# A change to a kernel

A Trainium2 kernel in Tile. Each change is traced through the code before it is run; then its result is given, and at the end why.

## The inputs

From the reference program:

~~~python
D_MODEL = 1024
BATCH = 1
SEQ = 1024
DEPTH = 2
N_EVEN = (DEPTH + 1) // 2
N_ODD = DEPTH // 2
ALPHA = (2 * DEPTH) ** 0.25
BETA = (8 * DEPTH) ** -0.25
LN_EPS = 1e-5
SC_WIDTH = D_MODEL
SC_KERNEL = 3
SSM_INNER = D_MODEL
SSM_HEADDIM = 64
SSM_HEADS = SSM_INNER // SSM_HEADDIM
SSM_GROUPS = 2
SSM_STATE = 128
SSM_CONV = 4
SSM_CHUNK = 128
SSM_XBC = SSM_INNER + 2 * SSM_GROUPS * SSM_STATE
MIX0_IN = 3 * SC_WIDTH + SSM_INNER + SSM_XBC + SSM_HEADS
MIX0_OUT = SC_WIDTH + SSM_INNER
FOX_HEADS = 16
FOX_HEADDIM = D_MODEL // FOX_HEADS
FOX_WIDTH = FOX_HEADS * FOX_HEADDIM
FOX_IN = 3 * FOX_WIDTH + FOX_HEADS
FOX_BLOCK = 128
D_FF = 2816
FFN_KERNEL = 3
kernel_name = 'hybrid_sconv_ssd_fox_deepnorm'
~~~

The reference program's inputs, by name, type and shape:

~~~text
x: float32 [1, 1024, 1024]
sc_ssm_w_in: float32 [1, 1024, 5648]
sc_conv_w: float32 [1, 3, 1024]
ssm_conv_w: float32 [1, 4, 1536]
ssm_conv_b: float32 [1, 1536]
ssm_dt_bias: float32 [1, 16]
ssm_a_log: float32 [1, 16]
ssm_d: float32 [1, 16]
ssm_norm_g: float32 [1, 1024]
sc_ssm_w_out: float32 [1, 2048, 1024]
fox_w_in: float32 [1, 1024, 3088]
fox_b_f: float32 [1, 16]
fox_w_out: float32 [1, 1024, 1024]
ffn_w_up: float32 [2, 1024, 5632]
ffn_conv_w: float32 [2, 3, 5632]
ffn_conv_b: float32 [2, 5632]
ffn_w_down: float32 [2, 2816, 1024]
ln_mix_g: float32 [2, 1024]
ln_mix_b: float32 [2, 1024]
ln_ffn_g: float32 [2, 1024]
ln_ffn_b: float32 [2, 1024]
~~~

## The kernel

This version passes the check below. Parts that the changes do not touch are left out, as marked.

~~~python
import math
from contextlib import ExitStack
from itertools import chain
import concourse.bass as bass
import concourse.tile as tile
from concourse import mybir
from concourse._compat import with_exitstack
from concourse.masks import make_identity
F32 = mybir.dt.float32
F32R = mybir.dt.float32r
BF16 = mybir.dt.bfloat16
AF = mybir.ActivationFunctionType
# ... lines 13 to 15 left out
P = 128
L = 1024
D = 1024
NT = L // P
KD = D // P
NH = 16
DFF = 2816
NFF = DFF // P
ALPHA = 4.0 ** 0.25
EPS = 1e-5
MASKED = 1e38
LAG, VLAG = 2, 4
# ... lines 28 to 33 stand in the diff
        pool = lambda name, **k: ctx.enter_context(tc.tile_pool(name=name, **k))
        self.const = pool("const", bufs=1)
        self.xp = pool("xT", bufs=1)
        self.wp = pool("w", bufs=1)
        self.ps = pool("ps", bufs=1, space=PSUM)
        self.mm_next, self.after = 0, []
        self.low_engine = self.nc.vector
        self.dr = pool("dr", bufs=1, space=DRAM)
        self.small = pool("small", bufs=4)
        self.consts()
    def mm_ps(self):
        n, self.mm_next = self.mm_next, (self.mm_next + 1) % 3
        return self.ps.tile([P, L], F32, tag=f"mm{n}", name="mm")
    def sm_ps(self):
        return self.ps.tile([P, 512], F32, tag="sm", name="sm", bufs=2)
    def consts(self):
        nc, c, io = self.nc, self.const, self.io
        self.ident = c.tile([P, P], F32, name="ident")
        make_identity(nc, self.ident)
# ... lines 53 to 60 left out
    def params(self):
        nc, c, io = self.nc, self.const, self.io
        def load(name, shape, src):
# ... lines 64 to 66 left out
        self.ffn_cw = load("ffn_cw", [P, 2, 44, 3], io["ffn_conv_w"])
        self.ffn_cb = load("ffn_cb", [P, 2, 44], io["ffn_conv_b"])
# ... lines 69 to 77 left out
    def split(self, high, low, src, engine=None):
        self.nc.scalar.copy(high, src)
        (engine or self.nc.vector).tensor_sub(low, src, high.bitcast(F32))
    def raw(self, src):
        t = self.wp.tile([P, D], F32, tag="wraw", name="wraw", bufs=2)
        self.nc.sync.dma_start(t, src)
        return t
    def weight(self, src, into=None):
        h, l = into or [self.wp.tile([P, D], F32R, tag=t, name=t, bufs=2) for t in ("wh", "wl")]
        self.split(h, l, self.raw(src), self.low_engine)
        return h, l
    def pair(self, pool, tag, bufs):
        return [pool.tile([P, D], F32R, tag=tag + x, name=tag + x, bufs=bufs) for x in "hl"]
    def new_xT(self):
        self.xh = self.xp.tile([P, KD, L], F32R, tag="xh", name="xh")
        self.xl = self.xp.tile([P, KD, L], F32R, tag="xl", name="xl")
        self.fresh = 2
    def project(self, *srcs):
        nc = self.nc
        ws = [src if isinstance(src, (tuple, list)) else self.weight(src) for src in srcs]
        ps = [self.mm_ps() for _ in srcs]
        steps = [(half, k, t, n) for k in range(KD) for t in range(len(srcs)) for n in range(3) for half in range(2)]
        if self.fresh > 0:
            self.fresh -= len(srcs)
            steps.sort(key=lambda s: s[0])
        for half, k, t, n in steps:
            if half:
                while self.after:
                    self.after.pop(0)()
            h, l = ws[t]
            w, x = ((h, self.xh), (h, self.xl), (l, self.xh))[n]
            hs = slice(half * 512, half * 512 + 512)
            nc.tensor.matmul(ps[t][:, hs], lhsT=w[:, k * P:(k + 1) * P], rhs=x[:, k, hs],
                             start=(k == 0 and n == 0), stop=(k == KD - 1 and n == 2))
        return ps if len(srcs) > 1 else ps[0]
    def conv(self, out, ps, w, bias=None):
        nc = self.nc
        K = w.shape[-1]
        if bias is None:
            nc.scalar.activation(out, ps, AF.Copy, scale=w[:, K - 1:K])
        else:
            nc.scalar.activation(out, ps, AF.Identity, scale=w[:, K - 1:K], bias=bias)
# ... lines 120 to 129 stand in the diff
            for js in (range(n - late), range(n - late, n)):
                for i in block:
                    for j in js:
                        (yh, yl), (wh, wl) = ys[j], ws[j]
                        for m, (y, w) in enumerate(((yh, wh), (yh, wl), (yl, wh))):
                            for hs in (slice(0, 512), slice(512, D)):
                                nc.tensor.matmul(ps[i][:, hs], lhsT=y[:, i * P:(i + 1) * P], rhs=w[:, hs],
                                                 start=(j == 0 and m == 0), stop=(j == n - 1 and m == 2))
            while len(after) > XLAG - 1:
                after.pop(0)()
            after += [then for then in [evac(i, ps[i]) for i in block] if then]
    def log1p_exp_neg_abs(self, x, tmp):
        nc, V = self.nc, self.nc.vector
# ... lines 143 to 150 left out
        for c in (15, 13, 11, 9, 7, 5, 3):
            V.scalar_tensor_tensor(out=p, in0=p, scalar=1.0 / c, in1=z, op0=ALU.add, op1=ALU.mult)
        V.scalar_tensor_tensor(out=p, in0=p, scalar=1.0, in1=d, op0=ALU.add, op1=ALU.mult)
        return p
    def inv_sqrt(self, out, var, n):
        v = self.small.tile([P, n], F32, tag="isq", name="isq")
        self.nc.vector.tensor_scalar_add(v, var, EPS)
        self.nc.gpsimd.tensor_tensor(out, v, self.nhalf[:, :n], op=ALU.pow)
    def thin_weight(self, src, into):
        nc = self.nc
        raw = self.wp.tile([P, KD, P], F32, tag="wraw", name="wraw", bufs=2)
        nc.gpsimd.memset(raw, 0.0)
        nc.sync.dma_start(raw[:, :, :NH], src)
        self.split(*into, raw.rearrange("p k c -> p (k c)"))
        return into
    def token_major_16(self, ps, t):
        nc = self.nc
        nc.scalar.copy(t[:NH], ps[:NH])
        tp = self.sm_ps()
        for i in range(NT):
            nc.tensor.transpose(tp[:, i * NH:(i + 1) * NH], t[:NH, i * P:(i + 1) * P], self.ident[:NH, :NH])
        return tp
    def ln_params(self, pool, g, b, tag=None):
        t = [pool.tile([P, D], F32, name=n, **(dict(tag=tag, bufs=2) if tag else {})) for n in ("lng", "lnb")]
        for x, src in zip(t, (g, b)):
            self.nc.sync.dma_start(x, src.broadcast_to([P, D]))
        return t
    def layer_norm(self, r, ps, rsum, lg, lb, spare=None):
        nc, V = self.nc, self.nc.vector
        t = lambda name: self.small.tile([P, 1], F32, tag=name, name=name)
        nm, sq, rs = t("nm"), t("sq"), t("rs")
        V.tensor_scalar_mul(nm, rsum, -1.0 / D)
        squares, y = (ps, r) if spare is None else (spare, ps)
        nc.scalar.activation(squares, r, AF.Square, bias=nm, accum_out=sq)
        V.scalar_tensor_tensor(out=y, in0=r, scalar=nm, in1=lg, op0=ALU.add, op1=ALU.mult)
        V.tensor_scalar(sq, sq, 1.0 / D, EPS, op0=ALU.mult, op1=ALU.add)
        nc.gpsimd.tensor_tensor(rs, sq, self.nhalf[:, :1], op=ALU.pow)
        V.scalar_tensor_tensor(out=r, in0=y, scalar=rs, in1=lb, op0=ALU.mult, op1=ALU.add)
    def to_xT(self, i, r):
        nc = self.nc
        ts = slice(i * P, (i + 1) * P)
        for q in range(2):
            ps = self.sm_ps()
            for k in range(4):
                nc.tensor.transpose(ps[:, k * P:(k + 1) * P], r[:, (4 * q + k) * P:(4 * q + k + 1) * P], self.ident)
            ks = slice(4 * q, 4 * q + 4)
            self.split(self.xh[:, ks, ts], self.xl[:, ks, ts], ps.rearrange("p (k t) -> p k t", k=4))
    def ffn(self, layer, r, last):
        nc, tc, io = self.nc, self.tc, self.io
        xh, xl = self.xh, self.xl
        with tc.tile_pool(name=f"ffn{layer}", bufs=1) as fp:
            lg, lb = self.ln_params(fp, io["ln_ffn_g"][layer], io["ln_ffn_b"][layer])
            rsum = self.small.tile([P, NT], F32, tag="rsum", name="rsum", bufs=1)
            def up(j):
# ... lines 205 to 207 left out
                for c in (j, NFF + j):
                    ps = begun.pop(0) if begun else self.project(io["ffn_w_up"][layer, c])
                    a = fp.tile([P, L], F32, tag="ug", name="ug", bufs=4)
                    self.conv(a, ps, self.ffn_cw[:, layer, c], self.ffn_cb[:, layer, c:c + 1])
                    t.append(a)
                u, g = t
                nc.scalar.activation(g, g, AF.Silu)
                nc.vector.tensor_mul(u, u, g)
                h, l = self.pair(fp, "y", 4)
                self.split(h, l, u)
                return h, l
            spare = fp.tile([P, D], BF16, name="spare")
            ys = []
            groups = [range(g, g + 2) for g in range(0, NFF - 4, 2)] + [range(NFF - 4, NFF)]
            for group in groups:
                first, final = group[0] == 0, group[-1] == NFF - 1
                while len(ys) < min(group[-1] + 2, NFF):
                    ys.append(up(len(ys)))
                ws = []
                for n, j in enumerate(group):
                    into = self.pair(fp, "w", 3) if n < 3 else \
                        [fp.tile([P, D], F32R, tag="ug", name="w" + x, bufs=4) for x in "hl"]
                    ws.append(self.weight(io["ffn_w_down"][layer, j], into))
                if final and not last:
                    self.new_xT()
                def evac(i, ps):
                    nc.vector.scalar_tensor_tensor(out=r[i], in0=r[i], scalar=ALPHA if first else 1.0, in1=ps,
                                                   op0=ALU.mult, op1=ALU.add,
                                                   **({"accum_out": rsum[:, i:i + 1]} if final else {}))
                    if final:
                        self.layer_norm(r[i], ps, rsum[:, i:i + 1], lg, lb, spare if i > 4 else None)
                        if last:
                            nc.sync.dma_start(io["out"][i * P:(i + 1) * P, :], r[i])
# ... lines 241 to 246 stand in the diff
        win = io["sc_ssm_w_in"]
        self.new_xT()
        self.fresh = 0
        first = []
        for k in range(KD):
            if k < 2:
                first.append(self.weight(win[32 + k]))
            raw = self.rp.tile([P, L], F32, tag=f"r{k}", name="xraw")
            nc.sync.dma_start(raw, io["xT"][k])
            self.split(self.xh[:, k, :], self.xl[:, k, :], raw)
# ... lines 257 to 275 stand in the diff
                V.tensor_scalar_max(dtr, dtr, 0.0)
                V.scalar_tensor_tensor(out=dt, in0=lp, scalar=2.0, in1=dtr, op0=ALU.mult, op1=ALU.add)
                ea = self.small.tile([P, NH], F32, tag="ea", name="ea", bufs=1)
                nc.scalar.activation(ea, self.a_log, AF.Exp)
                V.scalar_tensor_tensor(out=chead(dta), in0=chead(dt), scalar=-1.0, in1=over_c(ea),
                                       op0=ALU.mult, op1=ALU.mult)
                aps = self.sm_ps()
                nc.tensor.matmul(aps[:, :P], lhsT=self.tri, rhs=dta, start=True, stop=True)
                acs, eacs, cd, dtd = sm("acs"), sm("eacs"), sm("cd"), sm("dtd")
                V.tensor_copy(acs, aps[:, :P])
                nc.scalar.activation(eacs, aps[:, :P], AF.Exp)
                tps = self.sm_ps()
                nc.tensor.matmul(tps[:, :P], lhsT=self.ones, rhs=dta, start=True, stop=True)
                nc.scalar.activation(cd, tps[:, :P], AF.Exp)
                V.tensor_sub(dtd, tps[:, :P], acs)
                nc.scalar.activation(dtd, dtd, AF.Exp)
                V.tensor_mul(dtd, dtd, dt)
                rps = self.sm_ps()
                nc.tensor.transpose(rps[:, :P], acs, self.ident)
# ... lines 295 to 314 stand in the diff
                        for c in range(4):
                            nc.tensor.transpose(tp[:, c * P:(c + 1) * P], a[:, (4 * q + c) * P:(4 * q + c + 1) * P], self.ident)
                        if j >= 8:
                            nc.scalar.copy(b[:, q * 512:q * 512 + 512], tp)
# ... lines 319 to 324 stand in the diff
                    gs = slice(g * 512, g * 512 + 512)
                    hs = slice(c * NH + g * 8, c * NH + g * 8 + 8)
# ... lines 327 to 333 stand in the diff
                                        acs[:, hs.start + h:hs.start + h + 1], 0.0, op0=ALU.subtract, op1=ALU.min)
# ... lines 335 to 351 stand in the diff
                    V.tensor_mul(heads(xc), heads(xc), self.d_skip[:, g * 8:g * 8 + 8].unsqueeze(2).broadcast_to([P, 8, 64]))
                    V.tensor_add(xc, xc, yps)
# ... lines 354 to 364 stand in the diff
                            V.tensor_mul(heads(S), heads(state[g]), per_head(cd, 64))
                            V.tensor_add(S, S, sps)
# ... lines 367 to 377 stand in the diff
                    nc.sync.dma_start(ya_d[j], q)
                    for g in range(2):
                        ssd(j, g)
            rstd = self.const.tile([P, 16], F32, name="rstd")
            def inv_rms(g, total):
                qps = self.sm_ps()
                for i in range(NT):
                    nc.tensor.matmul(qps[:, i:i + 1], lhsT=total[:, i * P:(i + 1) * P], rhs=self.ones[:, 0:1],
                                     start=True, stop=True)
                ms = self.small.tile([P, NT], F32, tag="ms", name="ms", bufs=1)
                V.tensor_scalar_mul(ms, qps[:, :NT], 1.0 / 512)
                self.inv_sqrt(rstd[:, g * NT:(g + 1) * NT], ms, NT)
            for j in range(8):
# ... lines 391 to 397 stand in the diff
                    hs = slice(q * 512, q * 512 + 512)
                    for c in range(4):
# ... lines 400 to 406 stand in the diff
                else:
                    V.tensor_add(total, total, sq)
# ... lines 409 to 424 stand in the diff
                        gcol = self.norm_g[:, j - 8:j - 7]
                        nc.scalar.activation(h, raw, AF.Copy, scale=gcol)
# ... lines 427 to 457 stand in the diff
            nc.sync.dma_start(x_d[i * P:(i + 1) * P, :], r_in[i])
        with tc.tile_pool(name="fox", bufs=1) as fp:
            scratch = [t[:, n * P:(n + 1) * P] for t in
                       [self.rp.tile([P, L], F32, tag=f"r{k}", name="scratch") for k in (6, 7)] for n in range(5)]
            tmp = scratch.pop
            mask = tmp()
            nc.gpsimd.memset(mask, 0.0)
# ... lines 465 to 469 left out
            V.tensor_copy(identr, self.ident)
            fps = self.token_major_16(self.project(self.thin_weight(io["fox_w_f"], [self.wp.tile([P, D], F32R, tag=t, name=t, bufs=2) for t in ("wh", "wl")])), self.rp.tile([P, L], F32, tag="r5", name="t16"))
            fl = tmp()
            chead = lambda a: a.rearrange("p (c h) -> p c h", h=NH)
            V.tensor_add(chead(fl), chead(fps[:, :P]), self.b_f.unsqueeze(1).broadcast_to([P, NT, NH]))
            lp = self.log1p_exp_neg_abs(fl, [tmp() for _ in range(4)])
            V.tensor_scalar_min(fl, fl, 0.0)
            lf = tmp()
            V.scalar_tensor_tensor(out=lf, in0=lp, scalar=-2.0, in1=fl, op0=ALU.mult, op1=ALU.add)
            cps = self.sm_ps()
            before = tmp()
            V.memset(before[:, :NH], 0.0)
            for i in range(NT - 1):
# ... lines 483 to 493 left out
            half = [slice(0, 512), slice(512, L)]
            sides = [(slice(0, 64), slice(64, P)), (slice(64, P), slice(0, 64))]
            tiles, done, early = {}, set(), []
            first, second, wide = [self.mm_ps() for _ in range(3)]
            places = [t[:, h] for h in half for t in (first, second)]
            def evacuations(pr, kind, n, ps):
# ... lines 500 to 508 left out
                if kind == "v":
# ... lines 510 to 516 left out
                    cs = slice(4 * n, 4 * n + 4)
# ... lines 518 to 534 left out
            def projections():
                work = [(pr, kind, base + pr) for pr in range(8) for kind, base in (("q", 0), ("k", 8), ("v", 16))]
                ready, pending = self.weight(win[work[0][2]]), iter(())
                for u, (pr, kind, _) in enumerate(work):
                    w, ready = ready, None
                    for n in range(2):
                        place = places.pop(0)
                        for m in range(KD * 3):
# ... lines 543 to 549 left out
                            if m == 0 and n == 0 and u + 1 < len(work):
                                ready = self.weight(win[work[u + 1][2]])
# ... lines 552 to 565 left out
            def scores(pr, e, i):
                q, kh, kl = [tiles[pr, kind][e] for kind in ("q", "kh", "kl")]
                n = (i + 1) * P
                ts = slice(i * P, n)
                if i == 0:
                    cb = bias[pr, e] = rotating("cb", [(self.rp, "r7"), (fp, "cb1")])
                    nc.sync.dma_start(cb, cum_d[2 * pr + e].rearrange("c t -> (c t)").unsqueeze(0).broadcast_to([P, L]))
                cb = bias[pr, e]
                parts = [slice(b, min(b + 512, n)) for b in range(0, n, 512)]
# ... lines 575 to 583 left out
                sm = self.small.tile([P, 1], F32, tag="sum", name="sum", bufs=8)
# ... lines 585 to 588 left out
            def weigh(pr, e, i):
# ... lines 590 to 595 left out
                for b in range(0, i + 1, 4):
# ... lines 597 to 601 left out
                    cs = slice(i % 2 * P, i % 2 * P + P)
                    self.split(pt[b // 2][:, :m, cs], pt[b // 2 + 1][:, :m, cs], tv)
                    yield 0.5 if i > 3 else 1.0
            def values(pr, e, g):
# ... lines 606 to 610 left out
                ops = self.sm_ps()
                for j in range(2 * g + 2):
                    cs = slice(P if j == 2 * g + 1 else 0, 256)
# ... lines 614 to 626 left out
            def output_projection():
                yh, yl = [self.xp.tile([P, KD, L], F32R, tag=t, name="y" + t) for t in ("xh", "xl")]
                ws = [early[0]]
# ... lines 630 to 635 left out
                for i in range(NT):
                    x = self.raw(x_d[i * P:(i + 1) * P, :])
                    for h in half:
                        place = places.pop(0)
# ... lines 640 to 649 left out
                    if i in rests:
                        j = rests[i]
                        y, w = lefts[j] = places_of(j)
                        for into, src in ((y, o_d[j]), (w, io["fox_w_out"][j])):
                            raw = self.rp.tile([P, L], F32, tag="r7", name="late")
# ... lines 655 to 658 left out
            def places_of(j):
                own = lambda tag, bufs: fp.tile([P, L], F32R, tag=tag, name="late", bufs=bufs)
                weights = lambda: [self.wp.tile([P, D], F32R, tag=t, name="late", bufs=2) for t in ("wh", "wl")]
# ... lines 662 to 672 left out
            steps = chain(projections(), output_projection())
# ... lines 674 to 679 left out
            for n in range(len(items) + VLAG):
                tasks, share = [], 0
                if n < len(items):
# ... lines 683 to 687 left out
                    tasks.append(scores(pr, e, i))
                if 0 <= n - LAG < len(items):
                    tasks.append(weigh(*items[n - LAG]))
                if n >= VLAG and items[n - VLAG][2] % 2:
                    pr, e, i = items[n - VLAG]
                    fill({(pr, "v", h) for h in range(1 + i // 4)})
                    tasks.append(values(pr, e, i // 2))
# ... lines 695 to 698 left out
            for _ in steps:
                pass
            self.weight(io["fox_w_out"][7], lefts[7][1])
            ys, ws = zip(*(lefts[j] for j in range(4, 8)))
            r = [self.rp.tile([P, D], F32, tag=f"r{i}", name=f"r{i}") for i in range(NT)]
            for i in range(NT):
                nc.sync.dma_start(r[i], x_d[i * P:(i + 1) * P, :])
            lg, lb = [fp.tile([P, D], F32, tag=t, name=t) for t in ("s2", "cb1")]
            nc.sync.dma_start(lg, io["ln_mix_g"][1].broadcast_to([P, D]))
            nc.sync.dma_start(lb, io["ln_mix_b"][1].broadcast_to([P, D]))
            rsum = self.small.tile([P, NT], F32, tag="rsum", name="rsum", bufs=1)
            self.new_xT()
            def evac(i, ps):
                V.scalar_tensor_tensor(out=r[i], in0=r[i], scalar=1.0, in1=ps, op0=ALU.mult, op1=ALU.add,
                                       accum_out=rsum[:, i:i + 1])
                self.layer_norm(r[i], ps, rsum[:, i:i + 1], lg, lb)
                return lambda: self.to_xT(i, r[i])
            self.down(ys, ws, evac, late=1)
# ... lines 717 to 724 stand in the diff
def trunk(ctx, tc, io):
    Net(ctx, tc, io).run()
def _inputs(a):
    import numpy as np
    c = np.ascontiguousarray
    cols = lambda w: c(w.reshape(8, P, -1, P).transpose(2, 1, 0, 3).reshape(-1, P, D))
    rows = lambda w: c(w.reshape(-1, P, w.shape[-1]))
    by_ch = lambda w: c(w.reshape(-1, w.shape[-1] // P, P).transpose(2, 1, 0))
    thin = lambda w: c(w.reshape(8, P, NH).transpose(1, 0, 2))
    x = a["x"][0]
    w0, w1 = a["sc_ssm_w_in"][0], a["fox_w_in"][0]
    return {
        "x": c(x),
        "xT": c(x.T.reshape(8, P, L)),
        "sc_ssm_w_in": cols(w0[:, :5632]),
        "sc_ssm_w_dt": thin(w0[:, 5632:]),
# ... lines 741 to 747 left out
        "sc_ssm_w_out": rows(a["sc_ssm_w_out"][0]),
        "fox_w_in": cols(w1[:, :3072]),
        "fox_w_f": thin(w1[:, 3072:]),
        "fox_b_f": c(a["fox_b_f"]),
        "fox_w_out": rows(a["fox_w_out"][0]),
        "ffn_w_up": c(np.stack([cols(w) for w in a["ffn_w_up"]])),
# ... lines 754 to 761 left out
def build(arrays):
    import concourse.bacc as bacc
    nc = bacc.Bacc("TRN2", target_bir_lowering=False, num_devices=1)
    io = {n: nc.dram_tensor(f"in_{n}", a.shape, mybir.dt.from_np(a.dtype), kind="ExternalInput").ap()
          for n, a in arrays.items()}
    io["out"] = nc.dram_tensor("out", (L, D), F32, kind="ExternalOutput").ap()
# ... lines 768 to 777 left out
~~~

## The check

Each version is built for the chip and then run in the instruction-level simulator with its race detector on. The run must end, and the outputs must be finite and agree with the reference within bounds. A version can fail by a data race, a semaphore race, a deadlock, NaN or inf, wrong values, a read of memory that it has not written, or a refusal by the build. The simulator fills memory that was never written with NaN and refuses most reads of bytes that still belong to an earlier tile. Tile gives a tile its slot at its first write; tiles of one tag take their slots in the order in which the code first writes them, while other ready work may be reordered; a deadlock over slots is found when the kernel is built. The race detector takes semaphore waits and drains, with what follows from them, as order. Queue order serves between TensorE's matmuls and transposes, except in the row-tile case below; on another engine it does not order a compute instruction's write after an earlier compute instruction's read, whatever the distance. It also counts as data races, when nothing orders them, two engines on one PSUM bank and 32-partition quadrant, reads included; two matmuls from different row tiles of one tiling mode into one bank and quadrant; and two Pool instructions in which different Q7 cores both read or both write the same 16 partitions, the cores being counted from each operand's start partition. A wait on an engine's compute instruction covers its earlier compute instructions. Most reads of SBUF or PSUM bytes last written under another tensor's name are refused, padding included.

## Change 1, to the kernel above

~~~diff
--- before.py
+++ after.py
@@ -28,6 +28,12 @@
 XLAG = 2
 LEAD = 12
 FILL, FILL7 = 36, 72
+class Ring:
+    def __init__(self, places):
+        self.places, self.n = list(places), -1
+    def __call__(self):
+        self.n += 1
+        return self.places[self.n % len(self.places)]
 class Net:
     def __init__(self, ctx, tc, io):
         self.ctx, self.tc, self.nc, self.io = ctx, tc, tc.nc, io
@@ -120,10 +126,93 @@
         for s in range(1, K):
             nc.vector.scalar_tensor_tensor(out=out[:, s:], in0=ps[:, :L - s], scalar=w[:, K - 1 - s:K - s],
                                            in1=out[:, s:], op0=ALU.mult, op1=ALU.add)
-    def down(self, ys, ws, evac, late=0):
+    def big(self, pool, n, name, dtype=F32):
+        return pool.tile([P, 2, L], dtype, tag=f"{pool.name}{n}", name=name)
+    def two(self, *a):
+        t = self.big(*a)
+        return [t[:, 0, :], t[:, 1, :]]
+    def new_combinations(self):
+        flat = [self.xp.tile([P, KD, L], F32R, tag=t, name=t).rearrange("p k l -> p (k l)") for t in ("xh", "xl")]
+        at = [f[:, n * 2048:(n + 1) * 2048] for f in flat for n in range(4)]
+        at += [self.big(self.xe, n, "xc", F32R).rearrange("p k l -> p (k l)") for n in range(6)]
+        at = [a.rearrange("p (k l) -> p k l", k=4) for a in at]
+        self.xc = [(at[2 * m], at[2 * m + 1]) for m in range(7)]
+    def to_xc(self, m, i, half):
+        ps = self.sm_ps()
+        for k in range(4):
+            self.nc.tensor.transpose(ps[:, k * P:(k + 1) * P], half[:, k * P:(k + 1) * P], self.ident)
+        ts = slice(i % 4 * P, i % 4 * P + P)
+        h, l = self.xc[m]
+        self.split(h[:, :, ts], l[:, :, ts], ps.rearrange("p (k t) -> p k t", k=4))
+    def combine(self, i, r):
+        a, b = r[i], r[i + 4]
+        lo, hi = slice(0, 512), slice(512, D)
+        G = self.nc.gpsimd
+        self.to_xc(2, i, b[:, hi])
+        G.tensor_tensor(a[:, lo], b[:, lo], a[:, lo], op=ALU.subtract)
+        self.to_xc(3, i, a[:, lo])
+        G.tensor_tensor(b[:, lo], b[:, hi], b[:, lo], op=ALU.subtract)
+        self.to_xc(5, i, b[:, lo])
+        G.tensor_tensor(b[:, hi], b[:, hi], a[:, lo], op=ALU.subtract)
+        self.to_xc(4, i, b[:, hi])
+        G.tensor_tensor(a[:, hi], a[:, hi], b[:, hi], op=ALU.subtract)
+        self.to_xc(6, i, a[:, hi])
+    def pair_weights(self, a, b, ops, sums):
+        G = self.nc.gpsimd
+        lo, hi = slice(0, 512), slice(512, D)
+        halves = lambda h, l: [(h[:, s], l[:, s]) for s in (lo, hi)]
+        ah, al = ops(), ops()
+        self.split(ah, al, a)
+        w = dict(zip(("a11", "a12"), halves(ah, al)))
+        s12, s34 = sums(), sums()
+        G.tensor_tensor(s12[:, lo], b[:, lo], b[:, hi], op=ALU.add)
+        G.tensor_tensor(s34[:, lo], a[:, lo], b[:, lo], op=ALU.subtract)
+        G.tensor_tensor(s12[:, hi], s12[:, lo], a[:, lo], op=ALU.subtract)
+        G.tensor_tensor(s34[:, hi], a[:, hi], s12[:, hi], op=ALU.subtract)
+        h, l = ops(), ops()
+        self.split(h, l, s12)
+        w.update(zip(("s1", "s2"), halves(h, l)))
+        bb = ops()
+        self.split(bb[:, lo], bb[:, hi], b[:, hi])
+        w["a22"] = bb[:, lo], bb[:, hi]
+        yield w
+        h, l = ops(), ops()
+        self.split(h, l, s34)
+        w.update(zip(("s3", "s4"), halves(h, l)))
+    def multiply(self, bank, w, m, more=False):
+        x = self.xc[m]
+        steps = [(k, n) for k in range(4) for n in range(3)]
+        for k, n in steps:
+            a, b = ((0, 0), (0, 1), (1, 0))[n]
+            self.nc.tensor.matmul(bank, lhsT=w[a][:, k * P:(k + 1) * P], rhs=x[b][:, k, :],
+                                  start=not more and (k, n) == steps[0], stop=(k, n) == steps[-1],
+                                  skip_group_check=True)
+    def pair_begin(self, w, c):
+        xy = self.mm_ps()
+        x, y = xy[:, :512], xy[:, 512:]
+        self.multiply(x, w["a11"], 0)
+        self.multiply(y, w["a12"], 1)
+        self.nc.scalar.copy(c[:, 0, :], x)
+        self.nc.vector.tensor_add(c[:, 0, :], c[:, 0, :], y)
+        return x
+    def pair_end(self, w, c, x):
+        nc, V = self.nc, self.nc.vector
+        zv = self.mm_ps()
+        z, v = zv[:, :512], zv[:, 512:]
+        self.multiply(z, w["s1"], 3)
+        nc.scalar.copy(c[:, 3, :], z)
+        self.multiply(v, w["s3"], 5)
+        V.tensor_add(c[:, 3, :], c[:, 3, :], v)
+        self.multiply(x, w["s2"], 4, more=True)
+        nc.scalar.copy(c[:, 1:3, :], x.unsqueeze(1).broadcast_to([P, 2, 512]))
+        V.tensor_add(c[:, 3, :], c[:, 3, :], x)
+        self.multiply(z, w["s4"], 2, more=True)
+        self.multiply(v, w["a22"], 6, more=True)
+        V.tensor_add(c[:, 1:3, :], c[:, 1:3, :], zv.rearrange("p (a b) -> p a b", a=2))
+    def down(self, ys, ws, evac, late=0, order=range(NT)):
         nc = self.nc
         n = len(ys)
-        blocks = [range(3)] + [[i] for i in range(3, NT)] if late else [[i] for i in range(NT)]
+        blocks = [order[:3]] + [[i] for i in order[3:]] if late else [[i] for i in order]
         after = self.after
         for block in blocks:
             ps = {i: self.mm_ps() for i in block}
@@ -241,6 +330,94 @@
                         else:
                             return lambda: self.to_xT(i, r[i])
                 self.down([ys[j] for j in group], ws, evac, late=1 if final else 0)
+    def ffn_pairs(self, layer):
+        nc, tc, io = self.nc, self.tc, self.io
+        V = nc.vector
+        y_d = self.dr.tile([NFF, P, L], F32, name="y_d")
+        first = [self.rp.tile([P, L], F32, tag=f"r{i}", name="wr") for i in (0, 4)]
+        rt = lambda i: self.rp.tile([P, L], F32R, tag=f"r{i}", name="wo")
+        ops = Ring([rt(1), rt(5), rt(2), rt(6), *self.two(self.eb, 3, "wo", F32R), rt(3), rt(7)])
+        sums = Ring(self.two(self.eb, 2, "ws"))
+        cs = Ring([self.big(self.eb, n, "c").rearrange("p k l -> p (k l)").rearrange("p (a b) -> p a b", a=4)
+                   for n in range(2)])
+        wide = {t: [self.wp.tile([P, L], F32, tag=t, name=n, bufs=2) for n in ns]
+                for t, ns in (("wraw", ("wr", "wr")), ("wh", ("wr", "ug")), ("wl", ("ug", "ug")))}
+        raws = Ring(wide["wraw"] + wide["wh"][:1])
+        ug = Ring(wide["wh"][1:] + wide["wl"])
+        def prepare(j):
+            src = [io["ffn_w_up"][layer, c] for c in (j, NFF + j)]
+            t = first if j == 0 else [raws(), raws()]
+            for a, b in zip(t, src):
+                nc.sync.dma_start(a, b)
+            return self.pair_weights(*t, ops, sums)
+        def gate(j, c):
+            flat = c.rearrange("p a b -> p (a b)")
+            u, g = ug(), ug()
+            for a, n, s in ((u, j, slice(0, L)), (g, NFF + j, slice(L, 2 * L))):
+                self.conv(a, flat[:, s], self.ffn_cw[:, layer, n], self.ffn_cb[:, layer, n:n + 1])
+            nc.scalar.activation(g, g, AF.Silu)
+            V.tensor_mul(u, u, g)
+            nc.sync.dma_start(y_d[j], u)
+        ready = prepare(0)
+        w, c = next(ready), cs()
+        next(ready, None)
+        ops.places += [rt(0), rt(4)]
+        x = self.pair_begin(w, c)
+        while self.after:
+            self.after.pop(0)()
+        for j in range(NFF):
+            ready = prepare(j + 1) if j + 1 < NFF else iter(())
+            then = next(ready, None)
+            self.pair_end(w, c, x)
+            next(ready, None)
+            if then:
+                c2 = cs()
+                x = self.pair_begin(then, c2)
+            gate(j, c)
+            if then:
+                w, c = then, c2
+        r = [self.rp.tile([P, D], F32, tag=f"r{i}", name=f"r{i}") for i in range(NT)]
+        for i in range(NT):
+            nc.sync.dma_start(r[i], self.x_d[i * P:(i + 1) * P, :])
+        lg, lb = [self.wp.tile([P, D], F32, tag="wl", name=n, bufs=2) for n in ("lng", "lnb")]
+        nc.sync.dma_start(lg, io["ln_ffn_g"][layer].broadcast_to([P, D]))
+        nc.sync.dma_start(lb, io["ln_ffn_b"][layer].broadcast_to([P, D]))
+        staged = Ring([self.wp.tile([P, D], F32, tag=t, name="raw", bufs=2) for t in ("wraw", "wraw", "wh", "wh")])
+        rsum = self.small.tile([P, NT], F32, tag="rsum", name="rsum", bufs=1)
+        spare = self.eb.tile([P, D], BF16, tag="spare", name="spare")
+        of = lambda pool, n: self.two(pool, n, "yw", F32R)
+        fours = lambda a: [a[n:n + 4] for n in range(0, len(a), 4)]
+        side = lambda: fours([t for n in range(6) for t in of(self.xe, n)] + of(self.eb, 0) + of(self.eb, 1))
+        corner = lambda: [of(self.eb, 2) + of(self.eb, 3)]
+        def centre(*tags):
+            t = [self.xp.tile([P, KD, L], F32R, tag=t, name="yw" + t) for t in tags]
+            return fours([a[:, k, :] for a in t for k in range(KD)])
+        groups = [lambda: centre("xh"), side, lambda: centre("xl", "xh") + corner(), side,
+                  lambda: centre("xl") + corner(), side]
+        done = 0
+        for n, places in enumerate(groups):
+            begins, final = n == 0, n == len(groups) - 1
+            ys, ws = [], []
+            for place in places():
+                for into, src in ((ys, y_d[done]), (ws, io["ffn_w_down"][layer, done])):
+                    raw = staged()
+                    nc.sync.dma_start(raw, src)
+                    h, l = place[2 * (into is ws):][:2]
+                    self.split(h, l, raw)
+                    into.append((h, l))
+                done += 1
+            if final:
+                self.new_xT()
+            def evac(i, ps):
+                V.scalar_tensor_tensor(out=r[i], in0=r[i], scalar=ALPHA if begins else 1.0, in1=ps,
+                                       op0=ALU.mult, op1=ALU.add,
+                                       **({"accum_out": rsum[:, i:i + 1]} if final else {}))
+                if final:
+                    self.layer_norm(r[i], ps, rsum[:, i:i + 1], lg, lb, spare if i > 4 else None)
+                    return lambda: self.to_xT(i, r[i])
+            self.down(ys, ws, evac, late=1 if final else 0)
+        assert done == NFF
+        return r
     def mixer0(self):
         nc, tc, io = self.nc, self.tc, self.io
         V = nc.vector
@@ -257,19 +434,31 @@
         ya_d = self.dr.tile([8, P, L], F32, name="ya_d")
         acs_d = self.dr.tile([P, P], F32, name="acs_d")
         u_d = self.dr.tile([8, P, L], F32, name="u_d")
-        with ExitStack() as s1:
-            cq = s1.enter_context(tc.tile_pool(name="cq", bufs=1))
+        self.x_d = self.dr.tile([L, D], F32, name="x_d")
+        halves = lambda t: [t[:, :512], t[:, 512:]]
+        cv = Ring(self.two(self.eb, 0, "cv"))
+        if True:
             xs = [self.rp.tile([P, D], F32, tag=f"r{c}", name=f"xs{c}") for c in range(NT)]
-            with ExitStack() as s2:
-                sp = s2.enter_context(tc.tile_pool(name="ssd", bufs=1))
-                thin = self.thin_weight(io["sc_ssm_w_dt"], [cq.tile([P, D], F32R, tag="q", name="w16", bufs=2) for _ in "hl"])
-                third = self.weight(win[34], [sp.tile([P, D], F32R, tag="R", name="w34", bufs=3) for _ in "hl"])
+            if True:
+                rest = self.two(self.xe, 1, "Rx")
+                rx, xdts = rest[:1], Ring(halves(rest[1]))
+                bcs = self.two(self.xe, 2, "bc") + self.two(self.xe, 3, "bc")
+                btoks = self.two(self.xe, 4, "btok")
+                rest = self.two(self.xe, 5, "xy")
+                xdds, yos = Ring(halves(rest[0])), Ring(halves(rest[1]))
+                rest = self.two(self.eb, 2, "S")
+                Ss = [Ring(halves(t)) for t in rest]
+                rest = self.two(self.eb, 3, "sm")
+                places = [t[:, n * P:(n + 1) * P] for t in rest for n in range(8)]
+                cbs = Ring([places.pop(), places.pop()])
+                thin = self.thin_weight(io["sc_ssm_w_dt"], self.two(self.eb, 1, "thin", F32R))
+                third = self.weight(win[34], self.two(self.xe, 0, "third", F32R))
                 started = self.project(*first)
                 self.params()
-                sm = lambda name: sp.tile([P, P], F32, name=name)
+                sm = lambda name: places.pop()
                 chead = lambda a: a.rearrange("p (c h) -> p c h", h=NH)
                 over_c = lambda a: a.unsqueeze(1).broadcast_to([P, NT, NH])
-                dps = self.token_major_16(self.project(thin), cq.tile([P, L], F32, tag="cv", name="t16", bufs=2))
+                dps = self.token_major_16(self.project(thin), cv())
                 dtr, dt, dta = sm("dtr"), sm("dt"), sm("dta")
                 V.tensor_add(chead(dtr), chead(dps[:, :P]), over_c(self.dt_bias))
                 lp = self.log1p_exp_neg_abs(dtr, [sm(n) for n in ("e", "d", "z", "p")])
@@ -295,20 +484,21 @@
                 acsT = sm("acsT")
                 V.tensor_copy(acsT, rps[:, :P])
                 nc.sync.dma_start(acs_d, acsT)
+                qq = Ring(self.two(self.eb, 1, "q"))
                 bch, cch, btok = [], [], []
                 for j in range(12):
                     ps = started[j] if j < 2 else self.project(third if j == 2 else win[32 + j])
                     if j < 8:
-                        a = cq.tile([P, L], F32, tag="cv", name="cv", bufs=2)
+                        a = cv()
                     else:
-                        a = sp.tile([P, L], F32, name=f"bc{j}")
+                        a = bcs[j - 8]
                         (bch if j < 10 else cch).append(a)
                     self.conv(a, ps, self.ssm_cw[:, j], self.ssm_cb[:, j:j + 1])
                     nc.scalar.activation(a, a, AF.Silu)
                     if j >= 10:
                         continue
                     if j >= 8:
-                        b = sp.tile([P, L], F32, name=f"btok{j - 8}")
+                        b = btoks[j - 8]
                         btok.append(b)
                     for q in range(2):
                         tp = self.sm_ps()
@@ -319,6 +509,7 @@
                         else:
                             for c in range(4):
                                 nc.scalar.copy(xs[4 * q + c][:, j * P:(j + 1) * P], tp[:, c * P:(c + 1) * P])
+                Rs = Ring(self.two(self.xe, 0, "R") + rx)
                 state = [None, None]
                 def ssd(c, g):
                     cs = slice(c * P, (c + 1) * P)
@@ -327,7 +518,7 @@
                     heads = lambda a: a.rearrange("p (h d) -> p h d", h=8)
                     per_head = lambda a, n: a[:, hs].unsqueeze(2).broadcast_to([P, 8, n])
                     xc = xs[c][:, gs]
-                    R = sp.tile([P, L], F32, tag="R", name="R", bufs=3)
+                    R = Rs()
                     nc.sync.dma_start(R, acs_d[hs, :].rearrange("h t -> (h t)").unsqueeze(0).broadcast_to([P, L]))
                     for h in range(8):
                         V.tensor_scalar(R[:, h * P:(h + 1) * P], R[:, h * P:(h + 1) * P],
@@ -335,17 +526,17 @@
                     nc.scalar.activation(R, R, AF.Exp)
                     cps = self.sm_ps()
                     nc.tensor.matmul(cps[:, :P], lhsT=bch[g][:, cs], rhs=cch[g][:, cs], start=True, stop=True)
-                    cb = sp.tile([P, P], F32, tag="cb", name="cb", bufs=2)
+                    cb = cbs()
                     V.tensor_mul(cb, cps[:, :P], self.tri)
                     V.tensor_mul(heads(R), heads(R), cb.unsqueeze(1).broadcast_to([P, 8, P]))
-                    xdt = sp.tile([P, 512], F32, tag="xdt", name="xdt", bufs=2)
+                    xdt = xdts()
                     V.tensor_mul(heads(xdt), heads(xc), per_head(dt, 64))
                     yps = self.sm_ps()
                     for h in range(8):
                         nc.tensor.matmul(yps[:, h * 64:(h + 1) * 64], lhsT=R[:, h * P:(h + 1) * P],
                                          rhs=xdt[:, h * 64:(h + 1) * 64], start=True, stop=True)
                     if c < NT - 1:
-                        xdd = sp.tile([P, 512], F32, tag="xdd", name="xdd", bufs=2)
+                        xdd = xdds()
                         V.tensor_mul(heads(xdd), heads(xc), per_head(dtd, 64))
                         sps = self.sm_ps()
                         nc.tensor.matmul(sps, lhsT=btok[g][:, cs], rhs=xdd, start=True, stop=True)
@@ -354,11 +545,11 @@
                     if c > 0:
                         ops = self.sm_ps()
                         nc.tensor.matmul(ops, lhsT=cch[g][:, cs], rhs=state[g], start=True, stop=True)
-                        yo = sp.tile([P, 512], F32, tag="yo", name="yo", bufs=2)
+                        yo = yos()
                         V.tensor_mul(heads(yo), heads(ops), per_head(eacs, 64))
                         V.tensor_add(xc, xc, yo)
                     if c < NT - 1:
-                        S = sp.tile([P, 512], F32, tag=f"S{g}", name=f"S{g}", bufs=2)
+                        S = Ss[g]()
                         if c == 0:
                             V.tensor_copy(S, sps)
                         else:
@@ -367,11 +558,11 @@
                         state[g] = S
                 for j in range(8):
                     ps = self.project(win[8 + j])
-                    cc = cq.tile([P, L], F32, tag="cv", name="cv", bufs=2)
+                    cc = cv()
                     nc.scalar.copy(cc, ps)
                     ps = self.project(win[16 + j])
                     V.tensor_mul(cc, cc, ps)
-                    q = cq.tile([P, L], F32, tag="q", name="q", bufs=2)
+                    q = qq()
                     self.conv(q, cc, self.sc_cw[:, j])
                     ps = self.project(win[j])
                     V.tensor_mul(q, q, ps)
@@ -391,7 +582,7 @@
                 ps = self.project(win[24 + j])
                 if j == 4:
                     inv_rms(0, total)
-                u = cq.tile([P, L], F32, tag="cv", name="u", bufs=2)
+                u = cv()
                 nc.scalar.activation(u, ps, AF.Silu)
                 for q in range(2):
                     tp = self.sm_ps()
@@ -400,7 +591,7 @@
                         nc.tensor.transpose(tp[:, c * P:(c + 1) * P], xs[4 * q + c][:, j * P:(j + 1) * P], self.ident)
                     V.tensor_mul(u[:, hs], u[:, hs], tp)
                 nc.sync.dma_start(u_d[j], u)
-                sq = cq.tile([P, L], F32, tag="q", name="sq", bufs=2)
+                sq = qq.places[j % 4 > 0]
                 nc.scalar.activation(sq, u, AF.Square)
                 if j % 4 == 0:
                     total = sq
@@ -409,16 +600,15 @@
             r = [self.rp.tile([P, D], F32, tag=f"r{i}", name=f"r{i}") for i in range(NT)]
             for i in range(NT):
                 nc.sync.dma_start(r[i], io["x"][i * P:(i + 1) * P, :])
-            op = s1.enter_context(tc.tile_pool(name="op", bufs=1))
-            lg, lb = self.ln_params(cq, io["ln_mix_g"][0], io["ln_mix_b"][0], "q")
+            of = lambda pool, n: self.two(pool, n, "yw", F32R)
+            weights = lambda: [self.wp.tile([P, D], F32R, tag=t, name="yw", bufs=2) for t in ("wh", "wl")]
             rsum = self.small.tile([P, NT], F32, tag="rsum", name="rsum", bufs=1)
-            spare = [self.xp.tile([P, KD, L], F32R, tag=t, name="y" + t) for t in ("xh", "xl")]
-            for g in range(4):
-                final = g == 3
+            x_d, spare = self.x_d, []
+            def operands(chunks, places, stage=self.raw):
                 ys, ws = [], []
-                for j in range(4 * g, 4 * g + 4):
-                    h, l = self.pair(op, "y", 4) if g % 3 == 0 else [t[:, j - 4, :] for t in spare]
-                    raw = self.raw(ya_d[j] if j < 8 else u_d[j - 8])
+                for j, (y, w) in zip(chunks, places, strict=True):
+                    h, l = y
+                    raw = stage(ya_d[j] if j < 8 else u_d[j - 8])
                     if j < 8:
                         self.split(h, l, raw)
                     else:
@@ -427,31 +617,62 @@
                         V.scalar_tensor_tensor(out=l, in0=raw, scalar=gcol, in1=h.bitcast(F32),
                                                op0=ALU.mult, op1=ALU.subtract)
                     ys.append((h, l))
-                    ws.append(self.weight(io["sc_ssm_w_out"][j], self.pair(op, "w", 4) if j % 6 < 4 else None))
-                if final:
-                    self.new_xT()
-                def evac(i, ps):
-                    if g == 0:
-                        V.scalar_tensor_tensor(out=r[i], in0=r[i], scalar=ALPHA, in1=ps, op0=ALU.mult, op1=ALU.add)
-                    elif g == 1:
-                        V.tensor_add(r[i], r[i], ps)
-                    else:
-                        k = (g - 2) * NT + i
-                        V.scalar_tensor_tensor(out=r[i], in0=ps, scalar=rstd[:, k:k + 1], in1=r[i],
-                                               op0=ALU.mult, op1=ALU.add,
-                                               **({"accum_out": rsum[:, i:i + 1]} if final else {}))
-                    if final:
-                        self.layer_norm(r[i], ps, rsum[:, i:i + 1], lg, lb)
-                        return lambda: self.to_xT(i, r[i])
-                self.down(ys, ws, evac)
+                    h, l = w
+                    self.split(h, l, stage(io["sc_ssm_w_out"][j]))
+                    ws.append((h, l))
+                return ys, ws
+            def evac(i, ps):
                 if g == 0:
-                    inv_rms(1, total)
+                    V.scalar_tensor_tensor(out=r[i], in0=r[i], scalar=ALPHA, in1=ps, op0=ALU.mult, op1=ALU.add)
+                elif g < 3:
+                    k = (g - 1) * NT + i
+                    V.scalar_tensor_tensor(out=r[i], in0=ps, scalar=rstd[:, k:k + 1], in1=r[i],
+                                           op0=ALU.mult, op1=ALU.add)
+                else:
+                    V.scalar_tensor_tensor(out=r[i], in0=r[i], scalar=1.0, in1=ps, op0=ALU.mult, op1=ALU.add,
+                                           accum_out=rsum[:, i:i + 1])
+                    self.layer_norm(r[i], ps, rsum[:, i:i + 1], lg, lb)
+                    nc.sync.dma_start(x_d[i * P:(i + 1) * P, :], r[i])
+                    def then():
+                        if i < 4:
+                            self.to_xc(0, i, r[i][:, :512])
+                            self.to_xc(1, i, r[i][:, 512:])
+                        else:
+                            self.combine(i - 4, r)
+                    return then
+            g = 0
+            X, E = [lambda n, pool=pool: of(pool, n) for pool in (self.xe, self.eb)]
+            places = [(X(0), X(1)), (X(2), X(3)), (X(4), X(5)), (E(2), E(3)), (weights(), weights())]
+            self.down(*operands(range(5), places), evac)
+            inv_rms(1, total)
+            g = 1
+            centre = [self.xp.tile([P, KD, L], F32R, tag=t, name="yw" + t) for t in ("xh", "xl")]
+            places = [([t[:, k, :] for t in centre], [t[:, k + 4, :] for t in centre]) for k in range(4)]
+            self.down(*operands(range(8, 12), places), evac)
+            g = 2
+            places = [(X(0), X(1)), (X(2), X(3)), (X(4), X(5)), (E(2), E(3))]
+            self.down(*operands(range(12, 16), places), evac)
+            g = 3
+            lg, lb = self.two(self.eb, 1, "ln")
+            nc.sync.dma_start(lg, io["ln_mix_g"][0].broadcast_to([P, D]))
+            nc.sync.dma_start(lb, io["ln_mix_b"][0].broadcast_to([P, D]))
+            centre = [self.xp.tile([P, KD, L], F32, tag=t, name="raw" + t) for t in ("xh", "xl")]
+            staged = Ring([t[:, k, :] for k in range(3) for t in centre])
+            def stage(src):
+                t = staged()
+                nc.sync.dma_start(t, src)
+                return t
+            raws = [self.wp.tile([P, D], F32R, tag="wraw", name="yw", bufs=2) for _ in range(2)]
+            places = [(E(0), weights()), (weights(), raws), (E(2), E(3))]
+            final = operands(range(5, 8), places, stage)
+            self.new_combinations()
+            self.down(*final, evac, late=1, order=[0, 1, 4, 2, 5, 3, 6, 7])
         return r
     def attention(self, r_in):
         nc, tc, io = self.nc, self.tc, self.io
         V = nc.vector
         win = io["fox_w_in"]
-        x_d = self.x_d = self.dr.tile([L, D], F32, name="x_d")
+        x_d = self.x_d
         o_d = self.o_d = self.dr.tile([8, P, L], F32, name="o_d")
         cum_d = self.dr.tile([NH, NT, P], F32, name="cum_d")
         for i in range(NT):
@@ -717,8 +938,9 @@
         return r
     def run(self):
         self.rp = self.ctx.enter_context(self.tc.tile_pool(name="r", bufs=1))
-        r = self.mixer0()
-        self.ffn(0, r, False)
+        with self.tc.tile_pool(name="xe", bufs=1) as self.xe, self.tc.tile_pool(name="eb", bufs=1) as self.eb:
+            self.mixer0()
+            r = self.ffn_pairs(0)
         r = self.attention(r)
         self.ffn(1, r, True)
 @with_exitstack
~~~

### Trace

1. The diff, in order.
- `Ring`: a Python rotor over places.
- `big`/`two`: `[P, 2, L]` tiles on tags `xe0..5` and `eb0..3`.
- `new_combinations`, `to_xc`, `combine`: seven pairs `[P, 4, 512]` in `xh`, `xl`, `xe0..5`.
- `pair_weights`, `multiply`, `pair_begin`, `pair_end`: a seven-product scheme using the `mm` PSUM tags.
- `down`: gains `order`.
- `ffn_pairs`: replaces `ffn(0)`, using tags `r0..7`, `wraw`, `wh`, `wl`, and DRAM `y_d`.
- `mixer0`: pools `cq`, `ssd`, `op` give way to the shared pools. The output projection runs as chunks 0-4, 8-11, 12-15, 5-7.
- `x_d`: created in `mixer0`, reused by `attention`.
- `run`: opens `xe` and `eb`.

2. Space. The common part is `xp` 64 KiB, `wp` 24, `r` 32 = 120 KiB. New: `xe` 6 x 8 = 48, `eb` 4 x 8 = 32, `spare` 2, giving 202 KiB = 206848 bytes. The old `ffn` pool held 8 (lng, lnb) + 16 (ug) + 32 (y) + 24 (w) + 2 = 82, also 202 KiB. The printed diff adds nothing to `const` or `small`, so the peak equals one that the old `ffn` pool already reached.

3. `sm` places. There are 16 slices and `cbs` takes 2. Pops are dtr, dt, dta, four for the logarithm, acs, eacs, cd, dtd, acsT = 12 of 14. No pop from an empty list.

4. Tag reuse in `mixer0`. `thin` (eb1) is read by `project(thin)` before `qq` is written. `third` (xe0) is read at j=2, before `Rs`. `sq = qq.places[j % 4 > 0]`: j=0 gives place 0 as `total`, j=1..3 place 1. At j=4 `inv_rms(0, total)` is issued before place 0 is rewritten, and the tile dependence orders that write after the matmul reads. `inv_rms(1, total)` comes before the eb1 tile `ln`. Closed.

5. Projection groups. In g=0 five chunks meet five places, two of them from `weights()` calls that fill both `wh` and both `wl` slots. For g=1, `k = (g - 1) * NT + i` is 0..7 with chunks 8-11 (u 0-3). For g=2 it is 8..15 with chunks 12-15. All 16 chunks appear once. In g=3 six raw places serve six loads; they lie in `xh`/`xl`, whose g=1 operands are dead. The weight and y tiles use E(0), 2+2 `wh`/`wl`, both `wraw`, E(2), E(3), with eb1 kept for `ln`. No tile doubles up.

6. Block order. `[0, 1, 4], [2], [5], [3], [6], [7]`. Does any `combine` run before its partner's transposes? `after` keeps one entry before each block's callbacks are appended, so it pops 0, 1; 4; 2; 5; 3 and leaves 6 and 7. `combine(0)` follows then(0), `combine(1)` follows then(1). xc[0] and xc[1] need then(0..3), all traced by the last block. So `pair_begin(w, c)` before the leftovers reads only complete data, and `combine(2)`, `combine(3)` are popped before `pair_end`. The DMA to `x_d` is issued in `evac`, before `combine` overwrites r.

7. Do the new r tiles deadlock? `prepare(0)` writes `ops` places r1, r5 (released by `combine(1)`) and then r2, r6, while `combine(2)` is traced later and still reads the old r2, r6. The new write must wait for those reads. Does `combine(2)` need anything behind that write? Its inputs are old r tiles, `sm` PSUM, and xc tiles in `xl`/`xe` already started by `combine(0)`. `pair_begin` needs only r1, r5 and xc[0], xc[1]. The s34 write reaches eb3 and r3, which waits for `combine(3)`, equally independent. Since other ready work may pass the blocked write, there is no cycle. `attention` memsets `mask` in r7 before the leftover `to_xT` runs in `project`, a pattern of the same shape.

8. The `ops` ring. Seven per pair. j=0 takes 0..6: r1, r5, r2, r6, eb3a, eb3b, r3. Then r0 and r4 make ten, their `first` tiles being read out. j=1 starts at 7: r7, r0 for a; r4, r1 for s12; r5 for a22. r1 and r5 held a11/a12 of j=0, dead after `pair_begin`. After `pair_end(0)` it takes r2, r6, the dead s12. j=2: indices 4, 5 then 6, 7, then 8; live for j=1 are 9, 0, 1, 2, 3. Ten places, five live plus five new, exact; the same rotation holds through j=21.

9. Other rings. `raws` has 3, taking 2 per pair, and the previous raw tiles are read before the first yield. s34 of `sums` is split in the second `next`, before the next `prepare` rewrites it. `ug` takes 2 of 3 per gate. The first write of `wh` comes from `ug` in gate(0), the second from `raws` at j=2: two slots, both free.

10. Algebra. `combine` gives xc2=B22, xc3=T1=B12-B11, xc5=T3=B22-B12, xc4=T2=B22-T1, xc6=B21-T2=-T4. Weights: S1=A21+A22, S2=S1-A11, S3=A11-A21, S4=A12-S2. c0=P1+P2. c3=P5+P7+P1+P6=C22. c1=P1+P6+P5+P3=C12. c2=P1+P6+P7-P4=C21. Flat halves 0..1023 and 1024..2047 are channels j and NFF+j over all time. Correct.

11. PSUM accumulation. x, y, z, v each fill one 2 KiB bank. `start=not more and ...` clears only that bank. Does `more=True` still add? The PSUM page of the Trainium skill says bits stay set until the next first matmul covering that bank, and that a synchronised mid-group read is allowed. xy takes mm n, zv n+1, next xy n+2, next zv n again, after the last read of x. ScalarE and VectorE both read x's bank, within one tensor, where Tile serialises same-bank pairs.

12. Operands. GpSimd `tensor_tensor` touches only SBUF (r, raw, sums). The matmul operands of `multiply` are F32R, written by `split`. `x.unsqueeze(1).broadcast_to` is a PSUM read into 4-byte SBUF. Whether `skip_group_check` is known cannot be seen in printed lines.

13. Down projection. Places 2+4+5+4+3+4 = 22 = NFF. `place[2 * (into is ws):][:2]` gives y then w pairs. Group 0 uses `xh`, free after the last `pair_begin`; `side` uses xe and eb0/1 after `gate(21)`; corners use eb2/3. `new_xT` in the final group follows both centre tiles. `x_d` is read back in `ffn_pairs` after its writes and rewritten in `attention`, with dependences on one DRAM tile.

14. Weighing. No fault was followed to a failure. The riskiest new access is the early write of r2/r6 over tiles that pending `combine(2)` reads. It is closed by `while self.after: self.after.pop(0)()` depending on none of those writes. Residual risks are builder checks and the rounding growth of the combined products. Forecast: the version should pass.

Verdict before the run: it passes the check (chance of passing: 83 in 100).

### Result

The version passed the check. It also gave the right result on a Trainium2 chip.

## Why change 1 passed

A near version read memory that it had not written, or went out of bounds:

~~~text
RuntimeError: Attempt to read data for sbuf tensor xh_4514 (id: 256) accessed memory that's potentially conflicting with
  - rawxh_4485 (line 653, id: 245)
~~~

From that version to this one (the hunks that bear on the fault; 5 others are left out):

~~~diff
--- before.py
+++ after.py
@@ -661,5 +667,5 @@
             final = operands(range(5, 8), places, stage)
             self.new_combinations()
-            self.down(*final, evac, late=1, order=[0, 4, 1, 5, 2, 6, 3, 7])
+            self.down(*final, evac, late=1, order=[0, 1, 4, 2, 5, 3, 6, 7])
         return r
     def attention(self, r_in):
~~~

The easiest place to break is the hand-over from `down` to `pair_begin`. `multiply` reads `rhs=x[b][:, k, :]`, all 512 columns of `xc[0]` and `xc[1]`, which lie in `xh`. Columns 384 to 511 are written only by row tile 3's callback, through `to_xc(0, i, ...)` and `to_xc(1, i, ...)`. `pair_begin` stands before `while self.after`, so that callback must already have been popped.

`while len(after) > XLAG - 1`, with `XLAG = 2`, leaves one older callback before each block's own is added. With `order=[0, 1, 4, 2, 5, 3, 6, 7]` the pops are 0, 1; 4; 2; 5; 3, and 6 and 7 remain. Those are `combine(2)` and `combine(3)`, which `pair_begin` does not need.

The near order `[0, 4, 1, 5, 2, 6, 3, 7]` pops 0, 4; 1; 5; 2; 6 and leaves 3 and 7. Columns 384 to 511 of each 512-column block of `xh` had then not been rewritten. In the six blocks that `staged` covers they still held the `rawxh` staging bytes, which matches the message "xh_4514 ... conflicting with rawxh_4485". The reader is likely the first `multiply` in `pair_begin`, since the message names no instruction.

The deciding rule comes from the code and the check: a read traced before its write gets no dependence on that write, and most reads of bytes last written under another tensor's name are refused, a matmul's `rhs` here among them.

The trace in hindsight. The forecast was right. Step 6 decided it: it replayed the pops, found 6 and 7 left, and saw that `pair_begin` needs row tiles 0 to 3 only. Step 14 instead ranked the early writes to r2 and r6 as the riskiest access, while the near run broke at the order that step 6 checked. Step 5 is false in "two of them from `weights()` calls": one of the five places, `(weights(), weights())`, is built from two such calls. Its slot count still holds. Step 12 left `skip_group_check` open, and the successful build settles that it is accepted. The pass also settles step 14's doubts about builder checks and about rounding within the check's bounds. Steps 2 and 7 hold as counted, and the build found no lack of space and no slot deadlock.

To carry over. When deferred callbacks fill an operand and a new consumer is traced before the queue is drained, replay the pops for the exact block order and confirm that every column the consumer reads has been written by a callback already popped.
